# A change to a kernel

A Trainium2 kernel in Tile. Each change is traced through the code before it is run; then its result is given, and at the end why.

## The inputs

From the reference program:

~~~python
D_MODEL = 1024
BATCH = 1
SEQ = 128
DEPTH = 2
DEC_BATCH = 1
DEC_SEQ = 512
PAST_LEN = 128
GRID_W = 64
N_DIRS = 2
D_A = D_MODEL // 4
RW_HEAD = 64
H_A = D_A // RW_HEAD
LORA_W = 64
LORA_A = 64
LORA_G = 128
D_B = D_MODEL // 2
DIFF_DH = 64
H_B = D_B // (2 * DIFF_DH)
D_C = D_MODEL // 4
HY_ORDER = 2
HY_DIRS = 2
HY_BANDS = 16
HY_EMB = 1 + 2 * HY_BANDS
HY_FFN = 64
HY_TARGET = 1e-2
HY_SHORT_PCT = 0.3
HY_LONG_PCT = 1.5
D_FF = 4 * D_MODEL
ROPE_BASE = 10000.0
Q_BLOCK = 128
RMS_EPS = 1e-6
GN_EPS = 64e-5
COL_SIZES = (3 * D_A, 2 * LORA_W, 2 * LORA_A, LORA_G, D_B, D_B, D_B, 3 * D_C)
IN_COLS = sum(COL_SIZES)
kernel_name = 'hybrid_rwkv7_diffattn_hyena_dit_step'
_first_inputs = setup_inputs
_narrow_inputs = setup_inputs
~~~

The reference program's inputs, by name, type and shape:

~~~text
x_prompt: float32 [1, 128, 1024]
x_sample: float32 [1, 512, 1024]
state_rwkv: float32 [1, 2, 2, 4, 64, 64]
cache_k: float32 [1, 2, 128, 4, 2, 64]
cache_v: float32 [1, 2, 128, 4, 128]
c: float32 [1, 1024]
c_ctx: float32 [1024]
w_mod: float32 [2, 1024, 6144]
b_mod: float32 [2, 6144]
g_mix_pre: float32 [2, 1024]
g_mix_post: float32 [2, 1024]
g_ffn_pre: float32 [2, 1024]
g_ffn_post: float32 [2, 1024]
w_in: float32 [2, 1024, 3456]
rwkv_conv: float32 [2, 3, 768]
rwkv_w0: float32 [2, 2, 256]
rwkv_w2: float32 [2, 2, 64, 256]
rwkv_a0: float32 [2, 2, 256]
rwkv_a2: float32 [2, 2, 64, 256]
rwkv_g2: float32 [2, 128, 256]
rwkv_kk: float32 [2, 256]
rwkv_ka: float32 [2, 256]
rwkv_rk: float32 [2, 4, 64]
rwkv_ln_w: float32 [2, 256]
rwkv_ln_b: float32 [2, 256]
diff_lq1: float32 [2, 64]
diff_lk1: float32 [2, 64]
diff_lq2: float32 [2, 64]
diff_lk2: float32 [2, 64]
diff_subln: float32 [2, 128]
hy_conv_w: float32 [2, 3, 768]
hy_conv_b: float32 [2, 768]
hy_w1: float32 [2, 33, 64]
hy_b1: float32 [2, 64]
hy_freq: float32 [2, 64]
hy_w2: float32 [2, 64, 64]
hy_b2: float32 [2, 64]
hy_w3: float32 [2, 64, 1024]
hy_decay: float32 [2, 256]
hy_bias: float32 [2, 2, 256]
w_out: float32 [2, 1024, 1024]
w_ff1: float32 [2, 1024, 4096]
w_ff2: float32 [2, 4096, 1024]
~~~

## The kernel

This version passes the check below. Parts that the changes do not touch are left out, as marked.

~~~python
import math
from contextlib import ExitStack
import numpy as np
import concourse.bass as bass
import concourse.tile as tile
from concourse import mybir
F32 = mybir.dt.float32
F32R = mybir.dt.float32r
F16 = mybir.dt.float16
AF = mybir.ActivationFunctionType
ALU = mybir.AluOpType
AX = mybir.AxisListType
PSUM = bass.MemoryType.PSUM
P = 128
NL = 2
TL = 512
TC = 128
T = TL + TC
NT = T // P
# ... lines 20 to 25 left out
V_GMP, V_GFP, V_RCONV, V_W0, V_A0, V_KK, V_KA, V_RK, V_LNW, V_LNB = 0, 8, 16, 34, 38, 42, 44, 46, 48, 50
# ... lines 27 to 34 left out
def _consts():
# ... lines 36 to 41 left out
    tt, ss = s, t
    cm = []
    for d in range(2):
        for i in range(7):
            b = 1 << i
            lo, hi = (ss // b, tt // b) if d == 0 else (tt // b, ss // b)
# ... lines 48 to 50 left out
    hs = (f[:, None] // 64 == np.arange(2)[None]).astype(f32)
# ... lines 52 to 60 left out
    inv = (10000.0 ** (-np.arange(0, 32, 2, dtype=f32) / f32(32))).astype(f32)
# ... lines 62 to 68 left out
    for L, order in ((TL, np.concatenate([np.arange(0, TL, 2), np.arange(1, TL, 2)])), (TC, np.arange(TC))):
# ... lines 70 to 99 left out
class Net:
    def __init__(self, ctx, tc, I, O, dbg=None, nl=NL):
        self.ctx, self.tc, self.nc, self.I, self.O = ctx, tc, tc.nc, I, O
# ... lines 103 to 106 left out
    def psum(self, c, **kw):
        for nm, n in kw.items():
            self.n += 1
            setattr(self, nm, c.enter_context(self.tc.tile_pool(name=f"{nm}_{self.n}", bufs=n, space=PSUM,
                                                                reuse_waits="tile")))
    def sb(self, c, name, bufs, side=None):
        self.n += 1
        kw = {} if side is None else {"side": side}
        return c.enter_context(self.tc.tile_pool(name=f"{name}_{self.n}", bufs=bufs, reuse_waits="tile", **kw))
    def t(self, pool, shape, dt=F32, tag=None, nm=None, bufs=None):
        self.n += 1
        nm = nm or tag
        kw = {} if bufs is None else {"bufs": bufs}
        return pool.tile(shape, dt, name=f"{nm}_{self.n}", tag=tag, **kw)
    def split(self, h, l, src, he="v", le="v"):
        self.copy(he, h, src)
        eng = {"v": self.nc.vector, "g": self.nc.gpsimd}[le]
        eng.tensor_tensor(out=l, in0=src, in1=h.bitcast(F32), op=ALU.subtract)
    def copy(self, e, out, in_):
        if e == "a":
            self.nc.scalar.copy(out, in_)
        elif e == "v":
            self.nc.vector.tensor_copy(out, in_)
        else:
            self.nc.gpsimd.tensor_copy(out, in_)
    def pairA(self, dt, nm):
        x = self.t(self.pA, [P, 2, T], dt, "A", nm)
        return x[:, 0], x[:, 1]
    def pb2(self, nm="b2"):
        return self.t(self.b2, [P, 2, 512], F32, "b2", nm)
    def phz(self, nm="hz"):
        return self.t(self.hz, [P, 2, 512], F32, "hz", nm)
    def pb1(self, nm="b1"):
        return self.t(self.b1, [P, 512], F32, "b1", nm)
    def pc1(self, nm="c1"):
        return self.t(self.c1, [P, 512], F32, "c1", nm)
    def mm3(self, out, a, b, first, last):
# ... lines 144 to 146 left out
        nc.tensor.matmul(out, a[1], b[0], start=False, stop=last)
    def load_w(self, src, pool=None):
        nc = self.nc
        r = self.t(self.pwr, [P, 1024], F32, "wr")
        nc.sync.dma_start(r, src)
        if pool is None:
            h = self.t(self.pwh, [P, 1024], F32R, "wh")
            l = self.t(self.pwl, [P, 1024], F32R, "wl")
        else:
            h, l = (self.t(pool, [P, 1024], F32R, tg, bufs=4) for tg in ("sh", "sl"))
# ... lines 157 to 159 left out
    def col(self, i, n=1, p0=0, p1=P):
        return self.vec[p0:p1, i:i + n]
    def setup(self):
        nc, tc, ctx, I = self.nc, self.tc, self.ctx, self.I
        ep = lambda *a, **k: ctx.enter_context(tc.tile_pool(*a, **k))
        self.pc = ep(name="const", bufs=1)
        self.pl = ep(name="layer", bufs=2)
        self.pwr, self.pwh, self.pwl = ep(name="wr", bufs=3), ep(name="wh", bufs=2), ep(name="wl", bufs=2)
        self.pA = ep(name="A", bufs=8)
        self.b1 = ep(name="b1", bufs=2, space=PSUM, side="right")
        self.pd = ep(name="dram", bufs=1, space=bass.MemoryType.DRAM)
        pc = self.pc
        def cload(name, shape, dt=F32):
            x = self.t(pc, shape, dt, name)
# ... lines 174 to 176 left out
        self.gmask = cload("gmask", [P, 4 * P]).rearrange("p (d q) -> p d q", d=2)
        self.cmask = cload("cmask", [P, 14 * P], F16).rearrange("p (d i t) -> p d i t", d=2, i=7)
        self.hsum = cload("hsum", [P, 2])
        self.bones = cload("bones", [P, P])
        self.i2 = cload("i2", [P, 8]).rearrange("p (a b) -> p a b", a=4)
# ... lines 182 to 191 stand in the diff
        nc.vector.memset(self.ones, 1.0)
        self.vecs = [self.t(pc, [P, NV], F32, f"vec{l}") for l in range(NL)]
        self.sm = {}
        self.nrm = [self.t(pc, [P, 8], F32, f"nrm{l}") for l in range(NL)]
        cc = self.t(pc, [P, KD, 2], F32, "cc")
        nc.sync.dma_start(cc, I["cT"])
        self.sc = self.t(pc, [P, KD, 32], F32, "sc")
        nc.vector.memset(self.sc, 0.0)
        nc.scalar.activation(self.sc[:, :, 0:2], cc, AF.Silu)
    def small(self, l):
        nc, I = self.nc, self.I
# ... lines 203 to 215 left out
        nc.vector.scalar_tensor_tensor(out=nlam, in0=e[:, 1:2], scalar=-lam0, in1=e[:, 0:1],
                                       op0=ALU.add, op1=ALU.subtract)
# ... lines 218 to 227 left out
        self.sm[l] = (nlam, slw, omka, hb, hka)
    def mod_group(self, l, g, pool, res):
        nc, I = self.nc, self.I
        ps = self.t(self.pm, [P, 512], F32, self.pmtag, "psmod")
        for k in range(KD):
            for hf in range(2):
                w = self.t(self.pwr, [P, 2, 512], F32, "wr")
# ... lines 235 to 238 left out
                yield
# ... lines 240 to 251 left out
        res.append(rows)
    def mt(self, pool, nm):
        return self.t(pool, [P, T], F32, "S", nm)[:, :512]
    def mod_cols(self, rows, js):
        ps = self.t(self.pm, [P, 512], F32, self.pmtag, "pscol")
# ... lines 257 to 283 left out
    def mods(self, l, pool):
        rs = []
# ... lines 286 to 289 left out
    def mods_late(self, l, pool, out):
        rs = []
        yield from self.mod_group(l, 1, pool, rs)
        d1 = self.mod_rows(rs[0], (0, 1))
        S2 = self.mod_shift(self.mod_cols(rs[0], (2, 3)), "S2")
        yield
        yield from self.mod_group(l, 2, pool, rs)
        G2 = self.mod_scale(self.mod_cols(rs[1], (0, 1)), V_GFP, "G2", self.vecs[l])
        d2 = self.mod_rows(rs[1], (2, 3))
        out += [d1, S2, G2, d2]
        yield
        if l + 1 < self.nl:
            yield from self.mods(l + 1, pool)
    def rstd(self, pool, ss, n, eps, shape, nm="rstd"):
# ... lines 304 to 310 left out
        ps = self.pb2("psA")
# ... lines 312 to 327 left out
    def denseB(self, pss, srcs, act, order=None):
        n = len(srcs)
        order = order or range(n)
        for q, i in enumerate(order):
            w = self.load_w(srcs[i])
            for j in range(NT):
                self.pairs(pss[j], w, act, i, j, q == 0, q == n - 1)
    def pairs(self, ps, w, act, i, j, first, last):
        for kk in range(2):
            k = 2 * i + kk
            a = (act[0][k][:, j * P:(j + 1) * P], act[1][k][:, j * P:(j + 1) * P])
            b = (w[0][:, kk * 512:kk * 512 + 512], w[1][:, kk * 512:kk * 512 + 512])
            self.mm3(ps, a, b, first and kk == 0, last and kk == 1)
# ... lines 341 to 343 left out
    def dense_apart(self, srcs, act, pool):
        ws = [self.load_w(s, pool) for s in srcs]
        n = len(srcs)
        for j in range(NT):
# ... lines 348 to 350 left out
            yield j, ps
    def conv(self, u, w0, step, out, bias=None):
        nc = self.nc
        wm, wc, wp = (self.col(w0 + j * step) for j in range(3))
        if bias is None:
            nc.scalar.activation(out, u, AF.Copy, scale=wc)
        else:
            nc.scalar.activation(out, u, AF.Identity, scale=wc, bias=bias)
        for a, b in ((0, TL), (TL, T)):
            nc.vector.scalar_tensor_tensor(out=out[:, a + 1:b], in0=u[:, a:b - 1], scalar=wm, in1=out[:, a + 1:b],
                                           op0=ALU.mult, op1=ALU.add)
            nc.vector.scalar_tensor_tensor(out=out[:, a:b - 1], in0=u[:, a + 1:b], scalar=wp, in1=out[:, a:b - 1],
                                           op0=ALU.mult, op1=ALU.add)
# ... lines 364 to 366 left out
        ps = self.phz("ps640")
# ... lines 368 to 373 left out
    def headscale(self, pool, sq, n, eps, fn):
        nc = self.nc
        ps = self.pb1("pshs")
        for j in range(NT):
            nc.tensor.matmul(ps[:, 2 * j:2 * j + 2], sq[:, j * P:(j + 1) * P], self.hsum, start=True, stop=True)
        m = self.t(pool, [P, 2 * NT], F32, "hsm")
        nc.vector.tensor_scalar(out=m, in0=ps[:, :2 * NT], scalar1=1.0 / n, scalar2=eps, op0=ALU.mult, op1=ALU.add)
        r = self.t(pool, [P, 2 * NT], F32, "hsr")
        nc.gpsimd.tensor_tensor(out=r, in0=m, in1=self.mhalf.to_broadcast([P, 2 * NT]), op=ALU.pow)
        rb = sq
        nc.vector.tensor_copy(rb.rearrange("p (j f) -> p j f", f=64), r.unsqueeze(2).to_broadcast([P, 2 * NT, 64]))
        yield
        for a, b in ((0, 384), (384, T)):
            ps = self.pb1("pshb")
            for j in range(a, b, P):
# ... lines 389 to 408 stand in the diff
                sh = self.t(pool, [P, TL], F32, "rsh", bufs=1)
                nc.vector.stream_shuffle(sh, src[:, :TL], rot)
                s2 = sh
                nc.gpsimd.tensor_tensor(out=s2, in0=sh, in1=rope[:, 1], op=ALU.mult)
                cs = self.t(pool, [P, TL], F32, "rcs", bufs=1)
                nc.vector.tensor_tensor(out=cs, in0=src[:, :TL], in1=rope[:, 0], op=ALU.mult)
                if isq:
                    for m in range(2):
                        r = slice(64 * m, 64 * m + 64)
                        nc.vector.tensor_tensor(out=qp[r, m, :TL], in0=cs[r], in1=s2[r], op=ALU.add)
                        nc.scalar.copy(qp[r, m, TL:], src[r, TL:])
# ... lines 420 to 422 left out
            for j in range(NT):
                lat = j < 4
                nk = T if lat else TC
                pm = []
                s = self.t(pool, [P, 2], F32, "asum")
                for m in range(2):
                    q = qp[:, m, j * P:(j + 1) * P]
                    ps = self.t(self.pss, [P, 1024], F32, "pss")
                    if lat:
                        nc.tensor.matmul(ps[:, :TL], q, kr[:, :TL], start=True, stop=True)
                        nc.tensor.matmul(ps[:, TL:T], q, kr[:, TL:], start=True, stop=True)
                    else:
                        nc.tensor.matmul(ps[:, :TC], q, uk[:, TL:], start=True, stop=True)
                    mx = self.t(pool, [P, 1], F32, "amax")
# ... lines 437 to 443 stand in the diff
                nc.vector.reciprocal(rc, s[:, 1:2])
                cf = self.t(pool, [P, 1], F32, "acf")
                nc.vector.scalar_tensor_tensor(out=cf, in0=s[:, 0:1], scalar=rc, in1=self.nlam,
                                               op0=ALU.mult, op1=ALU.mult)
                e0 = self.t(pool, [P, 1], F32, "ae0")
                nc.vector.scalar_tensor_tensor(out=e0, in0=s[:, 0:1], scalar=128e-6, in1=s[:, 0:1],
                                               op0=ALU.mult, op1=ALU.mult)
# ... lines 451 to 457 stand in the diff
                    for i in range(w_ // P):
                        nc.tensor.transpose(pst[:, i * P:(i + 1) * P], w[:, i0 + i * P:i0 + (i + 1) * P], self.ident)
                    self.copy("a" if i0 or j % 2 else "v", wt[:, i0:i0 + w_], pst[:, :w_])
# ... lines 461 to 468 stand in the diff
                nc.scalar.activation(on, pso, AF.Square, accum_out=ss)
                sm = self.t(pool, [P, 1], F32, "asm")
                nc.vector.tensor_tensor(out=sm, in0=ss, in1=e0, op=ALU.add)
                r = self.t(pool, [P, 1], F32, "ars")
                nc.gpsimd.tensor_tensor(out=r, in0=sm, in1=self.mhalf, op=ALU.pow)
                nc.vector.tensor_scalar(out=on, in0=pso, scalar1=r, scalar2=None, op0=ALU.mult)
                nc.tensor.transpose(psy, on, self.ident)
                nc.scalar.activation(yb[:, j * P:(j + 1) * P], psy, AF.Copy, scale=self.slw)
            nc.sync.dma_start(self.Yd[2 + h], yb)
    def emit_mix(self, pool, tmp, mix, k):
        y = self.t(tmp, [P, T], F32, "ym")
# ... lines 480 to 486 left out
    def weave(*gens, back=None):
        gens = list(gens)
        while gens:
            for g in list(gens):
                try:
                    next(g)
                except StopIteration:
                    gens.remove(g)
            if back is not None:
                next(back, None)
    @staticmethod
# ... lines 498 to 596 stand in the diff
            ps = self.pb1("ps640")[:, :320]
            for i, (a, b) in enumerate(pairs):
# ... lines 599 to 605 stand in the diff
        v5 = lambda x: x.rearrange("p (j t) -> p j t", j=NT)
        ds_ = slice(64 * d, 64 * d + 64)
        sw, aa = S("sw"), S("aa")
        yield from self.each640([(w2[ds_, fs], tw[ds_])], lambda sl, ps: nc.scalar.activation(
            sw[:, sl], ps, AF.Tanh, scale=0.5, bias=self.hb[:, 2 * d + p:2 * d + p + 1]))
        nc.vector.tensor_scalar(out=sw, in0=sw, scalar1=0.5, scalar2=0.5, op0=ALU.mult, op1=ALU.add)
# ... lines 612 to 618 stand in the diff
        mid, end = (63, 127) if d == 0 else (64, 0)
# ... lines 620 to 628 stand in the diff
        Z, R = ZR[:, 0], ZR[:, 1]
        nc.scalar.activation(R, Lc, AF.Exp, scale=-CW)
        pend = self.t(pool, [P, NT], F32, "pend", bufs=4)
        nc.vector.tensor_copy(pend, v5(R)[:, :, end])
        nc.scalar.activation(Z, sw, AF.Exp, scale=-CW)
        pi = L
        nc.scalar.activation(pi, Lc, AF.Exp, scale=CW)
        nc.vector.scalar_tensor_tensor(out=Z, in0=Z, scalar=-2.0, in1=kk, op0=ALU.mult, op1=ALU.mult)
        nc.gpsimd.tensor_tensor(out=R, in0=R, in1=r, op=ALU.mult)
        yield
        BK = pair("BK")
        nc.vector.scalar_tensor_tensor(out=BK[:, 0], in0=aa, scalar=1.0, in1=kk, op0=ALU.add, op1=ALU.mult)
# ... lines 641 to 643 left out
        kd = kds if d == 0 else sw
        nc.vector.tensor_tensor(out=kd, in0=aa, in1=k, op=ALU.mult)
        nc.vector.tensor_tensor(out=BK[:, 1], in0=kd, in1=pi, op=ALU.mult)
        if d == 1:
            nc.gpsimd.tensor_tensor(out=kds, in0=kds, in1=kd, op=ALU.add)
        yield
        tok = pair("tok")
# ... lines 651 to 660 stand in the diff
            nc.vector.tensor_scalar(out=st[0][hs, hs], in0=s0[hs], scalar1=pmid[hs, order[0]:order[0] + 1],
                                    scalar2=None, op0=ALU.mult)
        q4 = lambda x: x.rearrange("p q (j t) -> p q j t", j=NT)
        w["s"][d] = {"d": d, "order": order, "Z": v5(Z), "R": v5(R), "BK": q4(BK), "tok": q4(tok), "st": st, "cur": 0,
                "pmid": pmid, "pend": pend}
    def tokmajor(self, out, src):
        for a, b in ((0, 384), (384, T)):
            ps = self.pb1("pstr")
            for j in range(a, b, P):
                self.nc.tensor.transpose(ps[:, j - a:j - a + P], src[:, j:j + P], self.ident)
            self.nc.scalar.copy(out[:, a:b], ps[:, :b - a])
            yield
    def bank4(self, pool, tag):
        return self.t(pool, [P, 512], F32, tag).rearrange("p (u t) -> p u t", u=4)
    def rw_inverse(self, G, pG, pool):
        nc = self.nc
        ent = G["ent"]
# ... lines 678 to 692 stand in the diff
            gm = self.gmask[:, s["d"]].rearrange("p (a t) -> p a t", a=2).unsqueeze(1).to_broadcast([P, 2, 2, P])
            for q, g in ((0, gb), (1, gk)):
                ps = self.bank4(self.b1, "b1")
                for e in range(2):
                    for a, x in ((0, "Z"), (1, "R")):
                        nc.tensor.matmul(ps[:, 2 * e + a], bp[:, q, e], s[x][:, j], start=True, stop=True)
                nc.vector.tensor_tensor(out=g[:, i].rearrange("p e a t -> p e (a t)"),
                                        in0=ps.rearrange("p (e a) t -> p e (a t)", e=2),
# ... lines 701 to 707 stand in the diff
            vw = lambda x: x.rearrange("p (i e) t -> p i e t", i=2)
            cm = lambda i, f=0: self.cmask[:, ::-1 if f else 1, i].unsqueeze(2).to_broadcast([P, 2, 2, P])
        else:
            vw = lambda x: x
            cm = lambda i, f=0: self.cmask[:, d ^ f, i].unsqueeze(1).to_broadcast([P, 4, P])
# ... lines 713 to 730 stand in the diff
            for u in us:
# ... lines 732 to 739 stand in the diff
                nc.vector.tensor_tensor(out=er, in0=idu, in1=ps1, op=ALU.subtract)
            self.copy("a" if i % 2 else "v", tt16, ps2)
            yield
        ps = self.bank4(self.px, "px")
        for u in us:
            nc.tensor.matmul(ps[:, u], gb[:, u // 2, u % 2, 0], t16[:, u], start=True, stop=True)
        nc.vector.tensor_tensor(out=er, in0=ps, in1=er, op=ALU.add)
        yield
# ... lines 748 to 756 stand in the diff
        gb, gk, tf = G["gb"], G["gk"], G["tf"]
        for i in idx:
            s, j = G["ent"][i]
            lat = j < 4
            Z, R, order, pmid, pend = s["Z"], s["R"], s["order"], s["pmid"], s["pend"]
            St, Sn = s["st"][s["cur"]], s["st"][1 - s["cur"]]
            xa = self.bank4(self.pq, "pq")
            px, pa = xa[:, 0], xa[:, 1]
            if lat:
                nc.tensor.matmul(px, Z[:, j], St, start=True, stop=False)
            for e in range(2):
                es = slice(64 * e, 64 * e + 64)
                nc.tensor.matmul(px[:, es], gk[:, i, e, 0], vt[:, j, es], start=not lat, stop=e == 1 or not lat)
            X = self.t(pool, [P, P], F32, "sX")
            nc.scalar.copy(X, px)
            yield
            for e in range(2):
                es = slice(64 * e, 64 * e + 64)
                nc.tensor.matmul(pa[:, es], tf[:, 2 * i + e], X[:, es], start=True, stop=True)
            SA = self.t(pool, [P, P], F32, "sA")
            nc.vector.tensor_copy(SA, pa)
            yield
            pS = self.bank4(self.pq, "pq")[:, 0]
            nc.tensor.matmul(pS, s["tok"][:, 1, j], vt[:, j], start=True, stop=False)
            nc.tensor.matmul(pS, s["tok"][:, 0, j], SA, start=False, stop=True)
            if lat and j != order[3]:
                nxt = order[order.index(j) + 1]
# ... lines 784 to 787 left out
                for e in range(2):
                    es = slice(64 * e, 64 * e + 64)
                    nc.vector.scalar_tensor_tensor(out=Sn[es, es], in0=pS[es, es], scalar=scl[es],
                                                   in1=ssc[es, es], op0=ALU.mult, op1=ALU.add)
            elif not lat:
                so = self.t(pool, [P, 64], F32, "so")
                for e in range(2):
                    es = slice(64 * e, 64 * e + 64)
                    nc.vector.tensor_scalar(out=so[es], in0=pS[es, es], scalar1=pend[es, j:j + 1], scalar2=None,
                                            op0=ALU.mult)
                nc.sync.dma_start(O["stT"][l, s["d"], p], so)
            py = self.bank4(self.pq, "pq")[:, 0]
            if lat:
                nc.tensor.matmul(py, St, R[:, j], start=True, stop=False)
            for e in range(2):
                es = slice(64 * e, 64 * e + 64)
                nc.tensor.matmul(py[es], vt[:, j, es], gk[:, i, e, 1], start=not lat, stop=False)
                nc.tensor.matmul(py[es], SA[:, es], gb[:, i, e, 1], start=False, stop=True)
            if j in done:
                nc.vector.tensor_tensor(out=yacc[:, j], in0=yacc[:, j], in1=py, op=ALU.add)
            else:
                nc.scalar.copy(yacc[:, j], py)
                done.add(j)
            if lat:
                s["cur"] = 1 - s["cur"]
            yield
    def sinp(self, pool, out, x, shape):
        nc = self.nc
        q = self.t(pool, shape, F32, "hs", "hq")
# ... lines 817 to 823 left out
        nc, I = self.nc, self.I
# ... lines 825 to 928 left out
    def long_conv(self, l, o, z, gate, pool, last=False):
        nc = self.nc
        nrm = self.nrm[l]
        H = lambda dt, nm: self.t(pool, [P, 512], dt, "H", nm, bufs=13)
        c2 = lambda x: x.rearrange("p (a c) -> p a c", c=256)
        F = []
# ... lines 935 to 939 left out
        for a, b in ((0, 2), (2, 4), (4, 5)):
            ps = c2(self.pb1("psz"))
            for i in range(a, b):
                for ct in range(2):
                    if i < 4:
                        st = (i // 2) + 256 * (i % 2)
# ... lines 946 to 954 left out
        Z = []
# ... lines 956 to 972 left out
        ps = self.pb1("psz")
# ... lines 974 to 988 left out
        yc = cmul(zc[:, 0:1], zc[:, 1:2], F[0][:, 1024:].unsqueeze(1), F[1][:, 1024:].unsqueeze(1), 1)
        fold = {}
        for par in range(2):
            for cs in range(2):
# ... lines 993 to 995 left out
                h, lo = c2(H(F32R, "fh")), c2(H(F32R, "fl"))
# ... lines 997 to 999 left out
        for y in yc:
            h, lo = c2(H(F32R, "ch"))[:, :1], c2(H(F32R, "cl"))[:, :1]
# ... lines 1002 to 1005 left out
        for ct in range(2):
            cs_ = slice(ct * P, (ct + 1) * P)
            ps = c2(self.pb1("psz"))
            for par in range(2):
                for cs in range(2):
                    h, lo = fold[par, cs]
# ... lines 1012 to 1019 left out
            cv = self.t(pool, [P, T], F32, "hz", bufs=3)
# ... lines 1021 to 1037 left out
    def postnorm(self, halves, x, gate, pool):
        nc = self.nc
        ss = self.t(pool, [P, 2], F32, "pss")
# ... lines 1041 to 1051 left out
    def norm_tok(self, x, out, pool):
        nc = self.nc
        ss = self.t(pool, [P, 1], F32, "ss")
        nc.scalar.activation(out, x, AF.Square, accum_out=ss)
        r = self.rstd(pool, ss, D, 1e-6, [P, 1])
        nc.vector.tensor_scalar(out=out, in0=x, scalar1=r, scalar2=None, op0=ALU.mult)
    def act_tiles(self):
        x = [self.t(self.pA, [P, 2, T], F32R, "A", f"act{k}") for k in range(KD)]
        return [y[:, 0] for y in x], [y[:, 1] for y in x]
    def norm_feat(self, xn, j0, j1, G, S, act, pool):
# ... lines 1062 to 1064 left out
        for k in range(KD):
# ... lines 1066 to 1071 left out
            nc.scalar.activation(y[:, :m], ps[:, :m], AF.Identity, scale=G[:, k, 0:1], bias=S[:, k, 0:1])
            if b > TL:
                nc.vector.tensor_scalar(out=y[:, m:w], in0=ps[:, m:w], scalar1=G[:, k, 1:2], scalar2=S[:, k, 1:2],
                                        op0=ALU.mult, op1=ALU.add)
            self.split(act[0][k][:, a:b], act[1][k][:, a:b], y[:, :w], "a" if k % 2 else "v", "g" if k % 4 == 0 else "v")
    def prologue(self, xsrc):
        nc = self.nc
        with ExitStack() as c:
            self.psum(c, b2=2, hz=1)
            ph = self.sb(c, "hf", 2, "right")
            pn = self.sb(c, "n", 2)
            px = self.sb(c, "nx", 5)
            self.pm, self.pmtag = self.b2, "b2"
            self.small(0)
            self.hyena_consts(ph)
            mods = self.mods(0, pn)
            for _ in range(3):
                next(mods)
            self.hyena_filters(0, ph)
            for _ in mods:
                pass
            act = self.act_tiles()
            xn = []
            for j in range(NT):
# ... lines 1096 to 1099 left out
                xn.append(y)
# ... lines 1101 to 1103 left out
            for i in range(1, self.nl):
                self.small(i)
                self.hyena_filters(i, ph)
        return act
    def columns(self, l, act, pR, ph):
        nc, I, O = self.nc, self.I, self.O
        hx = []
        for i in range(6):
            ps = self.denseA(I["w_in"][l, 17 + i], act, i < 2)
            u = self.t(ph, [P, T], F32, "uhr", bufs=2)
            self.copy("a", self.h2(u), ps)
            x = self.t(ph, [P, T], F32, f"hx{i}")
            self.conv(u, V_HCONV + i, 6, x, bias=self.col(V_HCB + i))
            hx.append(x)
            if "u" in self.dbg:
                nc.sync.dma_start(self.dbg["u"][17 + i], u)
        self.hyena(l, hx, ph)
# ... lines 1121 to 1132 stand in the diff
                nc.sync.dma_start(self.dbg["u"][i], u)
        return ur
    def layer(self, l, act, xsrc, xdst):
        nc, tc, I, O = self.nc, self.tc, self.I, self.O
        self.vec = self.vecs[l]
        last = l == self.nl - 1
        self.nlam, self.slw, self.omka, self.hb, self.hka = self.sm[l]
        dram = lambda nm, shape: self.t(self.pd, shape, F32, f"{nm}{l}")
# ... lines 1141 to 1178 stand in the diff
            pacc = self.sb(c0, "acc", 1)
            acc = [self.t(pacc, [P, D], F32, f"acc{j}") for j in range(NT)]
            with ExitStack() as c:
                pM = self.sb(c, "M", 1)
                px = self.sb(c, "x", 3)
                pm = self.sb(c, "nm", 2)
                pw = self.sb(c, "w4", 4)
                gate = self.mod_gate(d1, px)
                mix = [[None] * KD, [None] * KD]
                for k in (2, 3, 4, 5, 6, 7, 0, 1):
                    self.emit_mix(pM, pm, mix, k)
                pss = self.five()
                self.denseB(pss, [I["w_out"][l, 0, i] for i in range(4)], mix, (1, 2, 3, 0))
                for j in range(NT):
                    self.copy("a", acc[j][:, :512], pss[j])
# ... lines 1194 to 1205 left out
            px = self.sb(c0, "x", 2)
            pm = self.sb(c0, "nm", 2)
            gate = self.mod_gate(d2, px)
            pf = self.sb(c0, "f", 17)
            pw = self.sb(c0, "w4", 4)
            for ch in range(4):
                fh, fl = [], []
                for i in range(8):
                    ps = self.denseA(I["w_ff1"][l, ch * 8 + i], act, ch == 0 and i < 2)
# ... lines 1215 to 1218 left out
                    lo = self.t(pf, [P, T], F32R, "f")
                    self.split(h, lo, r, "a", "v")
                    fh.append(h)
                    fl.append(lo)
                for hf in range(2):
                    src = [I["w_ff2"][l, ch, hf, i] for i in range(4)]
                    hs = slice(hf * 512, hf * 512 + 512)
                    if ch < 3 or hf == 0:
                        pss = self.five()
                        self.denseB(pss, src, (fh, fl))
                        for j in range(NT):
                            if ch == 0:
                                self.copy("a", acc[j][:, hs], pss[j])
                            else:
                                nc.vector.tensor_tensor(out=acc[j][:, hs], in0=pss[j], in1=acc[j][:, hs], op=ALU.add)
            if not last:
                act = self.act_tiles()
            for j, ps in self.dense_apart(src, (fh, fl), pw):
# ... lines 1237 to 1242 left out
                if not last:
# ... lines 1244 to 1246 left out
            if not last:
# ... lines 1248 to 1258 left out
def _arrays(inp):
    A = np.ascontiguousarray
# ... lines 1261 to 1300 left out
_OUTS = {"y": (NT, P, D), "stT": (NL, 2, 2, P, 64), "ck": (NL, 4, P, P), "cv": (NL, P, 512)}
def _results(o):
    y = o["y"].reshape(T, D)
    st = o["stT"].reshape(NL, 2, 4, 64, 64).transpose(0, 1, 2, 4, 3)[None]
    ck = o["ck"].reshape(NL, 4, 2, 64, P).transpose(0, 4, 1, 2, 3)[None]
    cv = o["cv"].reshape(NL, P, 4, P)[None]
    A = np.ascontiguousarray
    return A(y[None, TL:]), A(y[None, :TL]), A(st), A(ck), A(cv)
def kernel(**inputs):
# ... lines 1310 to 1313 left out
    I = {k: nc.dram_tensor(f"in_{k}_dram", v.shape, mybir.dt.from_np(v.dtype), kind="ExternalInput").ap()
         for k, v in arrays.items()}
    O = {k: nc.dram_tensor(f"out_{k}_dram", s, F32, kind="ExternalOutput").ap() for k, s in _OUTS.items()}
# ... lines 1317 to 1320 left out
~~~

## The check

Each version is built for the chip and then run in the instruction-level simulator with its race detector on. The run must end, and the outputs must be finite and agree with the reference within bounds. A version can fail by a data race, a semaphore race, a deadlock, NaN or inf, wrong values, a read of memory that it has not written, or a refusal by the build. The simulator fills memory that was never written with NaN and refuses most reads of bytes that still belong to an earlier tile. Tile gives a tile its slot at its first write; tiles of one tag take their slots in the order in which the code first writes them, while other ready work may be reordered; a deadlock over slots is found when the kernel is built. The race detector takes semaphore waits and drains, with what follows from them, as order. Queue order serves between TensorE's matmuls and transposes, except in the row-tile case below; on another engine it does not order a compute instruction's write after an earlier compute instruction's read, whatever the distance. It also counts as data races, when nothing orders them, two engines on one PSUM bank and 32-partition quadrant, reads included; two matmuls from different row tiles of one tiling mode into one bank and quadrant; and two Pool instructions in which different Q7 cores both read or both write the same 16 partitions, the cores being counted from each operand's start partition. A wait on an engine's compute instruction covers its earlier compute instructions. Most reads of SBUF or PSUM bytes last written under another tensor's name are refused, padding included.

## Change 1, to the kernel above

~~~diff
--- before.py
+++ after.py
@@ -182,10 +182,6 @@
         self.tneg = cload("tneg", [P, NT])
         self.id16 = self.t(pc, [P, P], F16, "id16")
         nc.vector.tensor_copy(self.id16, self.ident)
-        self.smask = self.t(pc, [P, 2, NT, P], F16, "smask")
-        nc.vector.memset(self.smask, 1.0)
-        nc.vector.memset(self.smask[:, 0, :, 0:1], 0.0)
-        nc.vector.memset(self.smask[:, 1, :, P - 1:P], 0.0)
         self.mhalf = self.t(pc, [P, 1], F32, "mhalf")
         nc.vector.memset(self.mhalf, -0.5)
         self.ones = self.t(pc, [P, 1], F32, "ones")
@@ -389,20 +385,22 @@
                 nc.tensor.matmul(ps[:, j - a:j - a + P], rb[:, j:j + P], self.ident, start=True, stop=True)
             fn(slice(a, b), ps[:, :b - a])
             yield
-    def attention(self, l, vt, pool):
+    def attention(self, l, pool):
         nc, I, O = self.nc, self.I, self.O
         rot = [(i + 16) % 32 for i in range(32)]
         rope = self.t(pool, [P, 2, TL], F32, "rope", bufs=1)
         nc.sync.dma_start(rope, I["k_rope"].rearrange("p (a b) -> p a b", a=2))
-        cv = self.t(pool, [P, 512], F32, "cv", bufs=1)
-        nc.sync.dma_start(cv, I["cache_v"][l])
         for h in range(4):
+            hs = slice(h * P, (h + 1) * P)
+            vt = self.t(pool, [P, NT + 1, P], F32, "vt")
+            nc.sync.dma_start(vt[:, :NT], self.Vd[:, :, hs])
+            nc.sync.dma_start(vt[:, NT], I["cache_v"][l][:, hs])
             uk, uq = (self.t(pool, [P, T], F32, nm, bufs=n) for nm, n in (("kl", 2), ("ql", 1)))
             nc.sync.dma_start(uk, self.Qd[4 + h])
             nc.sync.dma_start(uq, self.Qd[h])
             kr = self.t(pool, [P, T], F32, "kr", bufs=1)
             nc.sync.dma_start(kr[:, TL:], I["cache_kT"][l, h])
-            qp = self.t(pool, [P, 2, T], F32, "qp")
+            qp = self.t(pool, [P, 2, T], F32, "qp", bufs=1)
             nc.gpsimd.memset(qp[64:, 0], 0.0)
             nc.gpsimd.memset(qp[:64, 1], 0.0)
             for src, isq in ((uk, 0), (uq, 1)):
@@ -437,7 +435,7 @@
                     nc.vector.tensor_reduce(out=mx, in_=ps[:, :nk], axis=AX.X, op=ALU.max)
                     nm = self.t(pool, [P, 1], F32, "anm")
                     nc.vector.tensor_scalar(out=nm, in0=mx, scalar1=-0.125, scalar2=None, op0=ALU.mult)
-                    pe = self.t(pool, [P, T], F32, "pexp", bufs=4)
+                    pe = self.t((self.pwh, self.pwl)[m], [P, 1024], F32, ("wh", "wl")[m], "pexp")[:, :T]
                     nc.scalar.activation(pe[:, :nk], ps[:, :nk], AF.Exp, bias=nm, scale=0.125, accum_out=s[:, m:m + 1])
                     pm.append(pe)
                 rc = self.t(pool, [P, 1], F32, "arec")
@@ -451,7 +449,7 @@
                 w = pm[0]
                 nc.vector.scalar_tensor_tensor(out=w[:, :nk], in0=pm[1][:, :nk], scalar=cf, in1=pm[0][:, :nk],
                                                op0=ALU.mult, op1=ALU.add)
-                wt = self.t(pool, [P, T], F32, "awt")
+                wt = self.t(self.pwr, [P, 1024], F32, "wr", "awt")[:, :T]
                 for i0 in range(0, nk, TL):
                     w_ = min(TL, nk - i0)
                     pst = self.t(self.pst, [P, 512], F32, "pst")
@@ -461,8 +459,8 @@
                 po = self.t(self.pso, [P, 512], F32, "pso")
                 pso, psy = po[:, :P], po[:, P:2 * P]
                 for i in range(nk // P):
-                    v = (vt[i] if i < 4 else cv) if lat else vt[4]
-                    nc.tensor.matmul(pso, wt[:, i * P:(i + 1) * P], v[:, h * P:(h + 1) * P],
+                    v = vt[:, (i if i < 4 else NT) if lat else 4]
+                    nc.tensor.matmul(pso, wt[:, i * P:(i + 1) * P], v,
                                      start=i == 0, stop=i == nk // P - 1)
                 on = self.t(pool, [P, P], F32, "aon")
                 ss = self.t(pool, [P, 1], F32, "ass")
@@ -498,99 +496,91 @@
     def chain(*gens):
         for g in gens:
             yield from g
-    def rwkv(self, l, ur, pR, pS, pool):
+    def rw_operands(self, l, ur, pool, tmp):
         nc, I = self.nc, self.I
-        lo = []
-        for nm in ("w2", "a2", "g2"):
-            x = self.t(pool, [P, 256], F32, nm, bufs=1)
+        pk, prw = pool
+        ptmp, psm = tmp
+        w2, a2 = (self.t(psm, [P, 256], F32, nm, bufs=1) for nm in ("w2", "a2"))
+        g2 = self.t(prw, [P, 256], F32, "g2", bufs=1)
+        for x, nm in ((w2, "w2"), (a2, "a2"), (g2, "g2")):
             nc.sync.dma_start(x, I[nm][l])
-            lo.append(x)
-        w2, a2, g2 = lo
-        self.bp = [self.t(pool, [P, 2, 2, P], F32, f"bp{i}", bufs=1) for i in range(4)]
+        smask = self.t(psm, [P, 2, NT, P], F16, "smask", bufs=1)
+        nc.gpsimd.memset(smask, 1.0)
+        nc.gpsimd.memset(smask[:, 0, :, 0:1], 0.0)
+        nc.gpsimd.memset(smask[:, 1, :, P - 1:P], 0.0)
+        self.npair = 0
+        uw, ua, ug0 = ur[6:9]
+        ug = self.t(pk, [P, T], F32, "ug", bufs=1)
+        nc.scalar.activation(uw, uw, AF.Tanh)
+        nc.scalar.activation(ug, ug0, AF.Tanh, scale=0.5)
+        nc.vector.tensor_scalar(out=ug, in0=ug, scalar1=0.5, scalar2=0.5, op0=ALU.mult, op1=ALU.add)
+        S = lambda nm: self.t(ptmp, [P, T], F32, "S", nm)
+        self.rw = [{"ug": ug, "g2": g2} for _ in range(2)]
+        def pair(nm):
+            self.npair += 1
+            if self.npair > 8:
+                return self.t(self.pA2, [P, 2, T], F32, "A2", nm)
+            return self.t(self.pA, [P, 2, T], F32, "A", nm)
+        for p in range(2):
+            w = self.rw[p]
+            r, k, v = (ur[2 * i + p] for i in range(3))
+            s = S("ksq")
+            nc.scalar.activation(s, k, AF.Square, scale=self.col(V_KK + p))
+            kk = S("kk")
+            yield from self.headscale(psm, s, 0.25, 4e-12, lambda sl, bc: nc.vector.scalar_tensor_tensor(
+                out=kk[:, sl], in0=k[:, sl], scalar=self.col(V_KK + p), in1=bc, op0=ALU.mult, op1=ALU.mult))
+            vt = self.t(pk, [P, T], F32, "vt")
+            yield from self.tokmajor(vt, v)
+            kds = self.t(pk, [P, T], F32, "bon")
+            w.update(r=r, k=k, kk=kk, kds=kds, vt=vt.rearrange("p (j t) -> p j t", j=NT), s=[None] * 2, done=set())
+            for d in range(2):
+                yield from self.rw_prep(l, p, d, w, uw, ua, w2, a2, smask, S, pair, prw, psm)
+            nc.vector.scalar_tensor_tensor(out=kds, in0=r, scalar=self.col(V_RK + p), in1=kds,
+                                           op0=ALU.mult, op1=ALU.mult)
+            yield from self.each640([(self.bones, kds)], lambda sl, ps: nc.vector.tensor_tensor(
+                out=kds[:, sl], in0=v[:, sl], in1=ps, op=ALU.mult))
+            w["bon"] = kds
+    def rw_scan(self, l, pool, pG, fin, back):
+        nc = self.nc
+        self.bp = [self.t(pool, [P, 2, 2, P], F32, f"bp{i}", bufs=1) for i in range(2)]
         for x in self.bp:
             nc.gpsimd.memset(x, 0.0)
-        self.nbp = self.ng = self.npair = 0
-        uw, ua, ug = ur[6:9]
-        nc.scalar.activation(uw, uw, AF.Tanh)
-        nc.scalar.activation(ug, ug, AF.Tanh, scale=0.5)
-        nc.vector.tensor_scalar(out=ug, in0=ug, scalar1=0.5, scalar2=0.5, op0=ALU.mult, op1=ALU.add)
-        S = lambda nm: self.t(pS, [P, T], F32, "S", nm)
-        W = [{}, {}]
-        self.rw = W
-        def pair(nm):
-            self.npair += 1
-            if self.npair in (9, 10):
-                x = self.t(self.pA2, [P, 2, T], F32, "A2", nm)
-            else:
-                x = self.t(self.pA, [P, 2, T], F32, "A", nm)
-            return x
-        def front(p):
-            w = W[p]
-            r, k, v = (self.t(pR, [P, T], F32, "S", nm) for nm in "rkv")
-            for i, x in ((1, k), (0, r), (2, v)):
-                self.conv(ur[2 * i + p], V_RCONV + 2 * i + p, 6, x)
-                yield
-            s = S("ksq")
-            nc.scalar.activation(s, k, AF.Square, scale=self.col(V_KK + p))
-            kk, vt, kds = S("kk"), S("vt"), S("kds")
-            yield from self.headscale(pool, s, 0.25, 4e-12, lambda sl, bc: nc.vector.scalar_tensor_tensor(
-                out=kk[:, sl], in0=k[:, sl], scalar=self.col(V_KK + p), in1=bc, op0=ALU.mult, op1=ALU.mult))
-            yield from self.tokmajor(vt, v)
-            w.update(r=r, k=k, v=v, kk=kk, kds=kds, vt=vt.rearrange("p (j t) -> p j t", j=NT), s=[None] * 2)
-        def prep(p, d):
-            yield from self.rw_prep(l, p, d, W[p], uw, ua, w2, a2, S, pair, pool)
-        def bonus(p):
-            w = W[p]
-            bon, kds, v = S("bon"), w["kds"], w["v"]
-            nc.vector.scalar_tensor_tensor(out=kds, in0=w["r"], scalar=self.col(V_RK + p), in1=kds,
-                                           op0=ALU.mult, op1=ALU.mult)
-            yield from self.each640([(self.bones, kds)], lambda sl, ps: nc.vector.tensor_tensor(
-                out=bon[:, sl], in0=v[:, sl], in1=ps, op=ALU.mult))
-            yacc = S("yacc")
-            w.update(bon=bon, yacc=yacc, y5=yacc.rearrange("p (j t) -> p j t", j=NT), done=set())
+        self.nbp = self.ng = 0
         def groups(p):
-            ss = W[p]["s"]
-            g = [[{"ent": [(ss[d], j) for j in ss[d]["order"][a:a + 2]]} for d in range(2)] for a in (0, 2)]
-            return g + [[{"ent": [(ss[0], 4), (ss[1], 4)]}]]
-        def inv(Gs):
-            return [self.rw_inverse(G, self.pG, pool) for G in Gs]
+            ss = self.rw[p]["s"]
+            g = [{"ent": [(ss[d], j) for j in ss[d]["order"][a:a + 2]]} for a in (0, 2) for d in range(2)]
+            return g + [{"ent": [(ss[0], 4), (ss[1], 4)]}]
+        def inv(p, Gs):
+            return [self.rw_inverse(G, pG, pool) for G in Gs]
         def states(p, Gs):
-            w = W[p]
-            if len(Gs) == 2:
-                return [self.rw_states(l, p, G, (0, 1), w["vt"], w["y5"], w["done"], pool) for G in Gs]
-            return [self.rw_states(l, p, Gs[0], (i,), w["vt"], w["y5"], w["done"], pool) for i in range(2)]
+            w = self.rw[p]
+            if "y5" not in w:
+                w["yacc"] = self.t(fin, [P, T], F32, "yacc")
+                w["y5"] = w["yacc"].rearrange("p (j t) -> p j t", j=NT)
+            one = lambda G, idx: self.rw_states(l, p, G, idx, w["vt"], w["y5"], w["done"], pool)
+            return [self.chain(one(Gs[d], (0, 1)), one(Gs[2 + d], (0, 1)), one(Gs[4], (d,))) for d in range(2)]
         def finish(p):
-            w = W[p]
+            w = self.rw[p]
             yacc, bon = w["yacc"], w["bon"]
-            yc = S("yc")
+            yc = self.t(fin, [P, T], F32, "yc", bufs=1)
             yield from self.each640([(self.bones, yacc)], lambda sl, ps: nc.vector.scalar_tensor_tensor(
                 out=yc[:, sl], in0=ps, scalar=-1.0 / 64, in1=yacc[:, sl], op0=ALU.mult, op1=ALU.add))
-            s = S("ysq")
+            s = yacc
             nc.scalar.activation(s, yc, AF.Square)
             yield from self.headscale(pool, s, 64.0, 64e-5, lambda sl, bc: nc.vector.scalar_tensor_tensor(
                 out=yc[:, sl], in0=yc[:, sl], scalar=self.col(V_LNW + p), in1=bc, op0=ALU.mult, op1=ALU.mult))
             nc.vector.scalar_tensor_tensor(out=yc, in0=yc, scalar=self.col(V_LNB + p), in1=bon,
                                            op0=ALU.add, op1=ALU.add)
-            yield from self.each640([(g2[:, p * P:(p + 1) * P], ug)], lambda sl, ps: nc.vector.tensor_tensor(
+            yield from self.each640([(w["g2"][:, p * P:(p + 1) * P], w["ug"])], lambda sl, ps: nc.vector.tensor_tensor(
                 out=yc[:, sl], in0=yc[:, sl], in1=ps, op=ALU.mult))
             nc.sync.dma_start(self.Yd[p], yc)
-        ch = self.chain
-        head = ch(front(0), prep(0, 0), prep(0, 1), bonus(0))
-        def rest(back):
-            A, B, C = groups(0)
-            self.weave(*inv(A), back=back)
-            self.weave(*states(0, A), *inv(B), front(1), back=back)
-            self.weave(*states(0, B), *inv(C), prep(1, 0), back=back)
-            self.weave(*states(0, C), ch(prep(1, 1), bonus(1)), back=back)
-            A1, B1, C1 = groups(1)
-            self.weave(finish(0), *inv(A1), back=back)
-            self.weave(*states(1, A1), *inv(B1), back=back)
-            self.weave(*states(1, B1), *inv(C1), back=back)
-            self.weave(*states(1, C1), back=back)
-            self.weave(finish(1), back=back)
-            for _ in back:
-                pass
-        return head, rest
+        g0, g1 = groups(0), groups(1)
+        self.weave(*inv(0, g0), back=back)
+        self.weave(*states(0, g0), *inv(1, g1), back=back)
+        self.weave(finish(0), *states(1, g1), back=back)
+        self.weave(finish(1), back=back)
+        for _ in back:
+            pass
     def each640(self, pairs, fn):
         for hf in range(2):
             sl = slice(hf * 320, hf * 320 + 320)
@@ -599,7 +589,7 @@
                 self.nc.tensor.matmul(ps, a, b[:, sl], start=i == 0, stop=i == len(pairs) - 1)
             fn(sl, ps)
             yield
-    def rw_prep(self, l, p, d, w, tw, ua, w2, a2, S, pair, pool):
+    def rw_prep(self, l, p, d, w, tw, ua, w2, a2, smask, S, pair, pool, psm):
         nc, I = self.nc, self.I
         r, k, kk, kds = w["r"], w["k"], w["kk"], w["kds"]
         fs = slice(p * P, (p + 1) * P)
@@ -612,7 +602,7 @@
         yield from self.each640([(a2[ds_, fs], ua[ds_])], lambda sl, ps: nc.scalar.activation(
             aa[:, sl], ps, AF.Tanh, scale=0.5, bias=self.hb[:, 4 + 2 * d + p:5 + 2 * d + p]))
         L = S("L")
-        sm = self.smask[:, d].rearrange("p j t -> p (j t)")
+        sm = smask[:, d].rearrange("p j t -> p (j t)")
         rev = slice(None) if d == 0 else slice(None, None, -1)
         nc.vector.tensor_tensor_scan(out=L[:, rev], data0=sm[:, rev], data1=sw[:, rev], initial=0.0,
                                      op0=ALU.mult, op1=ALU.add)
@@ -620,9 +610,10 @@
         yield
         pmid = self.t(pool, [P, NT], F32, "pmid", bufs=4)
         nc.scalar.activation(pmid, v5(L)[:, :, mid], AF.Exp, scale=-CW)
-        Lc = S("Lc")
-        nc.vector.tensor_tensor(out=v5(Lc), in0=v5(L), in1=v5(L)[:, :, mid:mid + 1].to_broadcast([P, NT, P]),
-                                op=ALU.subtract)
+        lm = self.t(psm, [P, NT], F32, "lmid")
+        nc.vector.tensor_copy(lm, v5(L)[:, :, mid])
+        Lc = L
+        nc.vector.tensor_tensor(out=v5(L), in0=v5(L), in1=lm.unsqueeze(2).to_broadcast([P, NT, P]), op=ALU.subtract)
         nc.gpsimd.tensor_tensor(out=sw, in0=Lc, in1=sw, op=ALU.subtract)
         yield
         ZR = pair("ZR")
@@ -651,10 +642,10 @@
         for q in range(2):
             yield from self.tokmajor(tok[:, q], BK[:, q])
         order = [0, 1, 2, 3] if d == 0 else [3, 2, 1, 0]
-        st = [self.t(pool, [P, P], F32, f"st{i}") for i in range(2)]
+        st = [self.t(pool, [P, P], F32, f"st{i}", bufs=4) for i in range(2)]
         for x in st:
             nc.gpsimd.memset(x, 0.0)
-        s0 = self.t(pool, [P, 64], F32, "s0")
+        s0 = self.t(psm, [P, 64], F32, "s0")
         nc.sync.dma_start(s0, I["stT"][l, d, p])
         for e in range(2):
             hs = slice(64 * e, 64 * e + 64)
@@ -678,15 +669,15 @@
         d = ent[0][0]["d"]
         mixed = ent[1][0]["d"] != d
         us = range(4)
-        if self.ng % 4 < 2:
+        if self.ng % 5 < 2:
             gb, gk = self.t(self.pwh, [P, 1024], F32, "wh", "gb"), self.t(self.pwl, [P, 1024], F32, "wl", "gk")
         else:
-            gb, gk = self.t(pG, [P, 1024], F32, "gb"), self.t(pG, [P, 1024], F32, "gk")
+            gb, gk = (self.t(pG, [P, 1024], F32, nm, bufs=3) for nm in ("gb", "gk"))
         self.ng += 1
         gb, gk = (x.rearrange("p (i e a t) -> p i e a t", i=2, e=2, a=2) for x in (gb, gk))
         G["gb"], G["gk"] = gb, gk
         for i, (s, j) in enumerate(ent):
-            bp = self.bp[self.nbp % 4]
+            bp = self.bp[self.nbp % 2]
             self.nbp += 1
             nc.scalar.copy(bp[:64, :, 0], s["BK"][:64, :, j])
             nc.gpsimd.tensor_copy(bp[64:, :, 1], s["BK"][64:, :, j])
@@ -701,7 +692,7 @@
                                         in1=gm.rearrange("p e a t -> p e (a t)"), op=ALU.mult)
             yield
         H = lambda nm, bufs, dt=F16: self.t(pG, [P, 4, P], dt, nm, bufs=bufs)
-        m16 = H("m16", 3)
+        m16 = H("m16", 5)
         nc.gpsimd.tensor_tensor(out=m16.rearrange("p (i e) t -> p i e t", i=2), in0=gb[:, :, :, 0],
                                 in1=self.ident.unsqueeze(1).unsqueeze(1).to_broadcast([P, 2, 2, P]), op=ALU.add)
         if mixed:
@@ -713,18 +704,18 @@
         ps = self.bank4(self.px, "px")
         for u in us:
             nc.tensor.matmul(ps[:, u], m16[:, u], self.id16, start=True, stop=True)
-        t16 = H("t16", 3)
+        t16 = H("t16", 5)
         nc.vector.tensor_tensor(out=vw(t16), in0=vw(ps), in1=cm(0), op=ALU.mult)
-        tt16 = H("tt16", 3)
+        tt16 = H("tt16", 5)
         nc.gpsimd.tensor_tensor(out=vw(tt16), in0=vw(m16), in1=cm(0, 1), op=ALU.mult)
         yield
+        x16 = H("x16", 5)
         idu = self.ident.unsqueeze(1).to_broadcast([P, 4, P])
         for i in range(1, 7):
             last = i == 6
             ps = self.bank4(self.px, "px")
             for u in us:
                 nc.tensor.matmul(ps[:, u], m16[:, u], t16[:, u], start=True, stop=True)
-            x16 = H("x16", 3)
             nc.vector.tensor_tensor(out=vw(x16), in0=vw(ps), in1=cm(i), op=ALU.mult)
             yield
             ps1, ps2 = self.bank4(self.px, "px"), self.bank4(self.px, "px")
@@ -732,8 +723,8 @@
                 nc.tensor.matmul(ps1[:, u], tt16[:, u], x16[:, u], start=True, stop=True)
             for u in us:
                 nc.tensor.matmul(ps2[:, u], x16[:, u], tt16[:, u], start=True, stop=True)
-            dt, tg, nb = (F32, "t32", 2) if last else (F16, "t16", 3)
-            t16, tt16 = H(tg, nb, dt), H("t" + tg, nb, dt)
+            if last:
+                t16, tt16 = H("t32", 2, F32), H("tt32", 6, F32)
             nc.scalar.copy(t16, ps1)
             if last:
                 er = H("er", 1, F32)
@@ -748,9 +739,8 @@
         ps = self.bank4(self.px, "px")
         for u in us:
             nc.tensor.matmul(ps[:, u], er[:, u], tt16[:, u], start=True, stop=True)
-        tf = H("tf", 4, F32)
-        nc.vector.tensor_tensor(out=tf, in0=ps, in1=tt16, op=ALU.add)
-        G["tf"] = tf
+        nc.vector.tensor_tensor(out=tt16, in0=ps, in1=tt16, op=ALU.add)
+        G["tf"] = tt16
         yield
     def rw_states(self, l, p, G, idx, vt, yacc, done, pool):
         nc, O = self.nc, self.O
@@ -1121,12 +1111,19 @@
         ur = []
         for i in range(17):
             ps = self.denseA(I["w_in"][l, i], act)
-            u = self.t(pR, [P, T], F32, "S", f"u{i}")
+            if i < 14:
+                u = self.t(ph, [P, T], F32, "us", f"u{i}", bufs=2)
+            else:
+                u = self.t(pR, [P, T], F32, "S", f"u{i}")
             self.copy("a", self.h2(u), ps)
             if i < 8:
                 nc.sync.dma_start(self.Qd[i], u)
                 if i >= 4:
                     nc.sync.dma_start(O["ck"][l, i - 4], u[:, TL:])
+            elif i < 14:
+                x = self.t(pR, [P, T], F32, "S", "rkv")
+                self.conv(u, V_RCONV + i - 8, 6, x)
+                ur.append(x)
             else:
                 ur.append(u)
             if "u" in self.dbg:
@@ -1141,38 +1138,40 @@
         self.Yd = [dram(f"mix{i}_", [P, T]) for i in range(KD)]
         self.Qd = [dram(f"qk{i}_", [P, T]) for i in range(8)]
         x1d = dram("x1_", [NT, P, D])
-        cR, cV = ExitStack(), ExitStack()
-        pR = self.sb(cR, "ur", 10, "right")
+        self.Vd = dram("v_", [P, NT, 512])
+        cR = ExitStack()
+        pR = self.sb(cR, "ur", 9, "right")
         with ExitStack() as c:
             self.psum(c, b2=2, hz=1)
             with ExitStack() as ch:
                 ur = self.columns(l, act, pR, self.sb(ch, "hy", 1))
-            pV = self.sb(cV, "vt", 1)
-            vt = [self.t(pV, [P, 512], F32, f"vt{i}") for i in range(NT)]
+            pV = self.sb(c, "vs", 3)
             x, y = self.pb2("psB"), self.pb2("psB")
             pss = [x[:, 0], x[:, 1], y[:, 0], y[:, 1], self.pb1("psB1")]
             self.denseB(pss, [I["w_v"][l, i] for i in range(4)], act)
             for j in range(NT):
-                self.copy("v" if j % 2 else "a", vt[j], pss[j])
-            nc.sync.dma_start(O["cv"][l], vt[4])
-        pS = self.sb(cR, "rs", 9, "right")
-        prw = self.sb(cR, "rw", 2, "right")
-        with ExitStack() as c:
-            self.psum(c, pss=2, pst=1, pso=1)
-            self.attention(l, vt, self.sb(c, "at", 2))
-            head, rest = self.rwkv(l, ur, pR, pS, prw)
-            for _ in head:
-                pass
-        cV.close()
+                v = self.t(pV, [P, 512], F32, "vs")
+                self.copy("v" if j % 2 else "a", v, pss[j])
+                nc.sync.dma_start(self.Vd[:, j], v)
+                if j == 4:
+                    nc.sync.dma_start(O["cv"][l], v)
         late = []
         with ExitStack() as c:
+            prw = self.sb(c, "rw", 2)
+            pk = self.sb(c, "rk", 2)
+            self.pA2 = self.sb(c, "ra", 4)
+            ptmp, psm = self.sb(cR, "rt", 5, "right"), self.sb(cR, "rv", 2, "right")
+            with ExitStack() as ca:
+                self.psum(ca, pss=2, pst=1, pso=1)
+                self.attention(l, self.sb(ca, "at", 2))
+                for _ in self.rw_operands(l, ur, (pk, prw), (ptmp, psm)):
+                    pass
+            cR.close()
             self.psum(c, px=3, pq=2, pm=1)
             self.pmtag = "pm"
-            self.pG = self.sb(c, "rg", 2)
-            self.pA2 = self.sb(c, "ra", 2)
+            pfin = self.sb(c, "rf", 2)
             pM = self.sb(c, "rm", 2)
-            rest(self.mods_late(l, pM, late))
-        cR.close()
+            self.rw_scan(l, prw, self.sb(c, "rg", 2), pfin, self.mods_late(l, pM, late))
         d1, S2, G2, d2 = late
         with ExitStack() as c0:
             self.psum(c0, b2=2, c1=2)
~~~

### Trace

1. Hunks in order.
- `setup`: drops the constant `smask`.
- `attention`: drops the `vt` argument and `cv`; per-head `vt` `[P, NT+1, P]` comes from `self.Vd` and `cache_v`; `qp` bufs=1; `pexp` moves to tags `wh`/`wl`, `awt` to `wr`; new `v` index.
- `rwkv` splits into `rw_operands` (pools `rk`, `rw`, `rt`, `rv`, tags `A`/`A2`) and `rw_scan` (pools `rw`, `rg`, `rf`); two `bp` tiles; five groups inverted in one `weave`.
- `rw_prep`: `smask` argument, `Lc = L` in place with `lm`, `st` bufs=4, `s0` in `psm`.
- `rw_inverse`: `ng % 5`, `gb`/`gk` bufs=3, `nbp % 2`, `m16`/`t16`/`tt16`/`x16` bufs=5, `tt32` bufs=6; `tf` is folded into `tt32`.
- `columns`: tag `us`, convolution done early into `S`.
- `layer`: `Vd`, new pool nesting.

2. Is `smask` written before it is read, and in a legal way? Three `nc.gpsimd.memset` calls fill `[P, 2, NT, P]` in SBUF at the top of `rw_operands`, all from partition 0, so each Q7 core keeps its own partitions. `rw_prep` reads `smask[:, d]` later, under the same tile. Tile tracks that, so it closes.

3. Attention values. `Vd` is written block by block by `nc.sync.dma_start(self.Vd[:, j], v)` for j = 0..4, and read by `vt[:, :NT]`. For lat, i = 0..3 gives blocks 0..3 and i = 4 gives `NT` = 5, the cache block. For j = 4, nk = 128, i = 0 gives block 4. That equals the old `vt[i] if i < 4 else cv`, and `vt[4]`. `Vd` is a DRAM pool tile, so its DMA order is tracked. `pexp` holds one `wh` and one `wl` slot per j out of two each, and `awt` one `wr` of three. No hold loops back here.

4. `columns` indices. i = 8..13 appends r0, r1, k0, k1, v0, v1; the convolution uses `V_RCONV + i - 8`, with i - 8 = 0..5, where the old one used `V_RCONV + 2 * i + p`. `ur[2 * i + p]` then picks the same, and `ur[6:9]` is i = 14, 15, 16. Tag `S` of `pR` holds 6 + 3 = 9 tiles, with bufs=9. Agrees.

5. Lifetimes in `rw_operands`. Pairs: three per (p, d), twelve in all; eight in `A`, four in `A2` with bufs=4. `ptmp` has five slots: ksq, kk, sw, aa, L for d = 0; d = 1 needs sw, aa, L while kk lives, and ksq, sw, aa, L of before are free, so four others serve. `pmid`, `pend`, `st0`, `st1` each have four slots for four (p, d). What outlives `cR.close()` is `vt`, `bon`, `ug` in `pk`, `g2` and the states in `prw`, and the pairs; none is in `rt`, `rv` or `ur`.

6. In-place `Lc = L`: `pmid` and `lm` read the middle column before the subtract writes it, and `lm` is a separate tile, so the broadcast operand is not overwritten mid-instruction. `R` reads `Lc` before `activation(pi, Lc, ...)` replaces it. Lines 641 to 643 are left out. The printed lines hold.

7. Slots of the inversion. `inv(0, g0)` returns five generators, and `self.weave(*inv(0, g0), back=back)` advances them one yield each per round. Every one has two entries and the same yields, so they stay in lockstep. m16, t16, tt16 and x16 need five each and have five. `gb`/`gk`: groups 0, 1 in `wh`/`wl`, 2, 3, 4 in bufs=3. `tt32` has six for five. But the last trip takes `H("t32", 2, F32)` and `H("er", 1, F32)`. Can five generators in lockstep pass through two `t32`, one `er` and `px=3`?

8. Run the i = 6 round by hand. First writes of tag `px` come in code order: g0 ps1, ps2; g1 ps1, ps2; g2 ps1, ps2; g3 ps1, ps2; g4 ps1, ps2; only in the next round g0's `ps` for `gb` times `t16`, then those of g1..g4, then the final `ps` of each.
- g0: `copy(t16, ps1)` takes t32 slot 0, `er` takes its only slot, `copy(tt16, ps2)` runs. Both banks come free.
- g1: t32 slot 1 is written, but `tensor_tensor(out=er, in0=idu, in1=ps1, ...)` has no `er` slot. ps2 is copied to `tt32` and freed. ps1 stays held.
- g2: `copy(t16, ps1)` has no `t32` slot, nor is there an `er`. ps2 is copied and freed; ps1 stays held.
- g3: ps1 takes the third bank, and is held for the same reason. ps2 finds no bank.

9. Can anything free a bank? g1's ps1 needs g0's `er` released. The last reader of g0's `er` is `matmul(ps[:, u], er[:, u], tt16[:, u])` in g0's last step, and before it comes `out=er, in0=ps, in1=er`, whose `ps` is a `px` tile. That tile is first written after g3 ps2, g4 ps1 and g4 ps2 in code order, so it cannot take a slot before them. g2's and g3's ps1 need g0's t32, last read by the same round's `matmul(ps[:, u], gb[...], t16[:, u])`, into that same `ps`. The chain is: g3 ps2 waits for a bank; the three banks wait for `er` and `t32`; those wait for g0's `ps`; that waits behind g3 ps2. It is a closed cycle. Reordering of other ready work (the `mods_late` stream uses `pm`) does not break it.

10. Does the count agree with the passing code? There, at most two inversions ran in one weave. g1 ps1 holds one bank, g0 `ps` uses one, g1 `ps` holds one, and g0's final `ps` takes the third: three banks just suffice, and two `t32` serve two generators. The old counts close; five generators do not.

11. Remaining places. `bp` with two tiles: copies wait for earlier matmuls, and the zero halves are never overwritten. `finish` squares into `yacc` after both `each640` halves have read it. `states` chains d = 0 and d = 1 over groups (0, 2, 4) and (1, 3, 4), the right order. PSUM pools sum to 4 + 1 + 1 + 2 = 8 banks, then 3 + 2 + 1 + 2 = 8. The SBUF total cannot be formed from the printed lines.

12. Weighing: the cycle over `px`, `er` and `t32` in the first weave of `rw_scan` arises on any schedule that keeps tag order, and a slot deadlock is found when the kernel is built, ahead of any value or race. A space refusal remains possible but is not shown. The forecast is a deadlock at the build.

Verdict before the run: it deadlocks (chance of passing: 6 in 100).

### Result

The version deadlocked.

~~~text
DeadlockException: Deadlock detected!
Tile sscl_1566_6273 (needed by I-6274, InstTensorTensor from kernel.py::775) is waiting for a slot of tag 'sscl' of pool 'rw_709' (bufs=2); all of that tag's slots are held by sscl_1509_6059, sscl_1513_6075.
Tile pq_1508_6056 (needed by I-6057, InstMatmult from kernel.py::770) is waiting for a slot of tag 'pq' of pool 'pq_1267' (bufs=2); all of that tag's slots are held by pq_1470_5878, pq_1472_5884.
Tile b1_1480_5910 (needed by I-5911, InstMatmult from kernel.py::689) is waiting for a slot of tag 'b1' of pool 'b1' (bufs=2); all of that tag's slots are held by b1_1476_5894, b1_1477_5900.
Tile gb_1474_5890 (needed by I-5899, InstTensorTensor from kernel.py::690) is waiting for a slot of tag 'wh' of pool 'wh' (bufs=2); all of that tag's slots are held by gb_1274_4950, gb_1278_4966.
Tile gk_1475_5891 (needed by I-5905, InstTensorTensor from kernel.py::690) is waiting for a slot of tag 'wl' of pool 'wl' (bufs=2); all of that tag's slots are held by gk_1275_4951, gk_1279_4967.
Tile er_1433_5726 (needed by I-5727, InstTensorTensor from kernel.py::731) is waiting for a slot of tag 'er' of pool 'rg_1271' (bufs=1); all of that tag's slots are held by er_1428_5710.
Tile t32_1436_5739 (needed by I-5741, InstTensorCopy from kernel.py::728) is waiting for a slot of tag 't32' of pool 'rg_1271' (bufs=2); all of that tag's slots are held by t32_1426_5707, t32_1431_5723.
Tile px_1440_5746 (needed by I-5751, InstMatmult from kernel.py::725) is waiting for a slot of tag 'px' of pool 'px_1266' (bufs=3); all of that tag's slots are held by px_1429_5713, px_1434_5729, px_1439_5745.
Tile wr_1875_7633 (needed by I-7634, InstDMACopy from kernel.py::151) is waiting for a slot of tag 'wr' of pool 'wr' (bufs=3); all of that tag's slots are held by wr_1866_7525, wr_1869_7561, wr_1872_7597.
If the tiles on a line above must be live at the same time, raise bufs= for their tag or give some of them another tag.
[cut]
~~~

## Trying a fix

Steps 8 and 9 found it. `px_1440` is their g3 ps2; `px_1429`, `px_1434` and `px_1439` hold `px`, while `er_1433` and `t32_1436` wait behind `er_1428`, `t32_1426` and `t32_1431`. The message's end is cut. Each inversion's tail must precede the next one's in code order.

~~~diff
--- before.py
+++ after.py
@@ -731,10 +731,10 @@
                 nc.vector.tensor_tensor(out=er, in0=idu, in1=ps1, op=ALU.subtract)
             self.copy("a" if i % 2 else "v", tt16, ps2)
-            yield
+            if not last:
+                yield
         ps = self.bank4(self.px, "px")
         for u in us:
             nc.tensor.matmul(ps[:, u], gb[:, u // 2, u % 2, 0], t16[:, u], start=True, stop=True)
         nc.vector.tensor_tensor(out=er, in0=ps, in1=er, op=ALU.add)
-        yield
         ps = self.bank4(self.px, "px")
         for u in us:
~~~

Each generator now writes ps1, ps2 and both later `px` tiles before the next one's ps1, so its `er` and `t32` are released without any later inversion. Two `t32`, one `er` and three banks then suffice, and no space is added. The second set of inversions waits only for the states, which use `pq`. A space refusal or a race that the deadlock hid remains the main risk. Chance of passing: 77 in 100.

The patched version passed the check.

The pass confirms that, with both yields gone, the slots suffice and the space fits; it was not run on a chip. The patch cures the fault. It gives up the lockstep of the last steps in code order, and `back` is advanced for two rounds fewer inside the first weave. "The second set of inversions waits only for the states" is false: its generators also take turns at `b1`, `px`, `t32` and `er`. Neither yield was tested alone. "Must" in "Each inversion's tail must precede the next one's" is too wide: with these slot counts the code before the change wove two inversions with their tails interleaved, and an `er` and a `t32` slot for each inversion would let every ps1 be freed as well, if the space allowed it, which was not tried.

## Why change 1 failed

The rule that decides the case stands under The check: tiles of one tag are first written in the order in which the code writes them. A tile that would free a slot is therefore no help when it is queued behind the tile that waits for that slot.

Before the change no weave held more than two inversions, and `px` with three slots, `t32` with two and `er` with one were enough for two.

On a chip. The build stops while the instructions are being ordered, so no program exists and nothing reaches a chip.

The trace in hindsight. Steps 7 to 9 decided it: they name the blocked tile and the tags that hold it, and the message bears them out.

Step 9 is false in one place: "g2's and g3's ps1 need g0's t32". Releasing g0's slot serves g2 alone; g3 needs the second release, that of g1's `t32`, and then `er`. The cycle stands without it.

Step 10 recounts correctly: with two generators g1 holds two `px` banks and g0's final tile takes the third.

Step 6 rested partly on left-out lines. The patched version, which differs in the two yields alone, settles the open SBUF total: the build had room. Its pass also agrees with steps 2 to 6 and 11 in the simulator. No second fault showed.

To carry over. When a change weaves more generators in lockstep, list the first writes of each shared tag in code order across all of them, and check that a holder's releasing step does not need a tile queued behind a waiter; raising some tags' `bufs` (`m16`, `t16`, `x16`) leaves `er`, `t32` and `px` to be counted.
